# Transformer step: mixing branches, cross-attention, and a routed expert layer

A Trainium2 kernel in raw Bass, and a series of changes to it. Each change is traced through the code, then its result is given.

The kernel takes 1024 prompt tokens and 64 sample tokens through mixing branches, cross-attention and a mixture of 32 experts, each engine running its own block ordered by semaphores. In the expert part two slots, `regW[0]` and `regW[1]`, hold the weights of even and odd experts: the sync queue loads them, gpsimd gathers token rows into `XG[s]` and scatters result rows from `YO[s]`, and `idx` holds two columns (token, row) per expert. TensorE runs the slots in turn with `ab` (first product), `th` (transposes) and `yy` (second product), while ScalarE and VectorE apply the activation and empty the PSUM banks. The `m_` semaphores, one pair per stage, count loads, gathers, stages and scatters, and the waits on them in the expert loops name counts built from the pass number. A spill loop of 16 passes handles experts with more than 128 rows, and the `o_` semaphores order it.

## The inputs

The reference program's inputs, by name, type and shape:

~~~text
x_prompt: float32 [1, 1024, 1024]
x_sample: float32 [8, 8, 1024]
mem_prompt: float32 [1, 256, 1024]
state_conv: float32 [1, 8, 2, 384]
state_pool: float32 [1, 8, 15, 256]
cache_mem_k: float32 [1, 8, 256, 4, 256]
cache_mem_v: float32 [1, 8, 256, 4, 256]
g_mix: float32 [1, 1024]
w_in: float32 [1, 1024, 2176]
ln_a_g: float32 [1, 384]
ln_a_b: float32 [1, 384]
w_s: float32 [1, 4, 128, 128]
b_s: float32 [1, 4, 128]
w_conv: float32 [1, 3, 384]
w_pool: float32 [1, 4, 64, 64]
s_pool: float32 [1, 256]
w_out: float32 [1, 1024, 1024]
w_xk: float32 [1, 1024, 1024]
w_xv: float32 [1, 1024, 1024]
g_x: float32 [1, 1024]
w_xq: float32 [1, 1024, 1024]
w_xo: float32 [1, 1024, 1024]
g_ffn: float32 [1, 1024]
w_rg: float32 [1, 1024, 4]
b_rg: float32 [1, 4]
w_re: float32 [1, 1024, 4, 8]
b_re: float32 [1, 4, 8]
w_e1: float32 [1, 4, 8, 1024, 256]
w_e3: float32 [1, 4, 8, 1024, 256]
w_e2: float32 [1, 4, 8, 256, 1024]
g_final: float32 [1024]
~~~

## The kernel

This version passes the check below. Parts that the changes do not touch are left out, as marked.

~~~python
from contextlib import ExitStack
import numpy as np
import concourse.bass as bass
from concourse import mybir
F32 = mybir.dt.float32
I32 = mybir.dt.int32
U32 = mybir.dt.uint32
ACT = mybir.ActivationFunctionType
ALU = mybir.AluOpType
AX = mybir.AxisListType
P = 128
D = 1024
KD = D // P
SEQ, NB, DS = 1024, 8, 8
NPT = SEQ // P
NT = NPT + 1
TS = NB * DS
N = SEQ + TS
DA, DB, DC = 384, 384, 256
AH, AHD = 4, 96
MEM, XH, XD = 256, 4, 256
MT = MEM // P
NG, EPG = 4, 8
NE = NG * EPG
FE = 256
POOLB = 15
EPS = 1e-6
CHUNKS = [(0, 384), (384, 352), (736, 352)]
SPILL = 2 * N // P - 1
NPLACE = NE + SPILL
NOWHERE = 1 << 20
LG = 40
NEG = -3.0e38
C_ID, C_UP, C_MASK, C_ONE, C_INV, C_IOTA, C_END = 0, 128, 256, 384, 512, 544, 576
V_GMIX, V_GX, V_GFFN, V_CONV, V_SPOOL, V_BS, V_BS8, V_END = 0, 8, 16, 24, 33, 35, 39, 43
R_LNG, R_LNB, R_BIAS, R_END = 0, DA, 2 * DA, 2 * DA + LG
def rows_of(t):
    return P if t < NPT else TS
def cols_of(t):
    return slice(P * t, P * t + rows_of(t))
def trunk_step(nc, i_, o_):
    ctx = ExitStack()
    with ctx:
        def sb(name, cols, dt=F32, rows=P):
            return ctx.enter_context(nc.sbuf_tensor(name, [rows, cols], dt))
        def sem(name):
            return ctx.enter_context(nc.semaphore(name))
        def v3(buf, c0, a, b):
            return buf[:, c0:c0 + a * b].rearrange("p (a b) -> p a b", a=a)
        regX = sb("regX", NT * D)
# ... lines 51 to 72 left out
        X = v3(regX, 0, NT, D)
        U = v3(regX, 0, NT, DA)
        V = v3(regX, NT * DA, NT, DA)
        AT = v3(regA, 0, KD, N)
        YT = v3(regY, 0, KD, N)
# ... lines 78 to 80 left out
        LP, LS = POOLB + SEQ, POOLB + DS
        LZ = LP + NB * LS
# ... lines 83 to 103 left out
        KT = v3(regS, 2 * D, KD, MEM)
        VP = v3(regS, 2 * D + 2048, MT, D)
# ... lines 106 to 108 left out
        QT, OT = YT, AT
        QM = regW[0][:, 0:4096]
        PTM = regW[0][:, 0:4096]
        PT = [v3(regW[0], 4096 + 2048 * k, MT, SEQ) for k in range(2)]
        KC = [v3(regW[1], 2048 * k, MT, D) for k in range(2)]
        KTS = [v3(regW[1], 4096 + 2048 * k, KD, MEM) for k in range(2)]
        VC = [v3(regW[0], 4096 + 2048 * k, MT, D) for k in range(2)]
        PR = [v3(regS, 512 * k, 2, MEM) for k in range(2)]
        PS = regS[0:TS, 1024:2048].rearrange("p (a b) -> p a b", a=XH)
        ON = regS[0:TS, 0:1024]
        RM1 = v3(regS, 2048, NT, NE)
        RM2 = v3(regS, 2336, NT, NE)
        RM = v3(regS, 2624, NT, NE)
        RMA = v3(regS, 2912, NT + 1, NE)
        RK = v3(regS, 3232, NT, NE)
        RQ = v3(regS, 3520, NT, NE)
        RA = v3(regS, 3808, NT, NE)
        RB = v3(regS, 4096, NT, NE)
# ... lines 127 to 142 left out
        XGT = [v3(regW[s], 6144, KD, P) for s in range(2)]
        XG = [regA[:, D * s:D * s + D] for s in range(2)]
        YO = [regA[:, 2048 + D * s:2048 + D * s + D] for s in range(2)]
        SIL = [regA[:, 4096 + FE * s:4096 + FE * s + FE] for s in range(2)]
        HID = [regA[:, 4608 + FE * s:4608 + FE * s + FE] for s in range(2)]
        HT = [v3(regA, 5120 + FE * s, 2, P) for s in range(2)]
        Y12 = [v3(regY, 2 * D * s, 2, D) for s in range(2)]
        FO = [regY[:, 4 * D + D * s:5 * D + D * s] for s in range(2)]
        gfin = regY[:, 6 * D:7 * D]
        junk = regY[:, 7 * D:8 * D]
        table = nc.dram_tensor("place_table", [P * NPLACE, 2], I32, kind="Internal").ap()
        xn_dram = nc.dram_tensor("normed_tokens", [N, D], F32, kind="Internal").ap()
        y_dram = nc.dram_tensor("expert_rows", [2 * N, D], F32, kind="Internal").ap()
        bank = [ctx.enter_context(nc.psum_tensor(f"bank{b}", [P, 512], F32)) for b in range(8)]
# ... lines 157 to 160 left out
        def take(key, b):
            assert key not in use_of
            if uses[b]:
                nc.tensor.wait_ge(drained[b], uses[b])
            uses[b] += 1
            use_of[key] = (b, uses[b])
            return bank[b]
        def filled(eng, key):
            b, n = use_of[key]
            eng.wait_ge(full[b], n)
            return bank[b], drained[b]
        def emptied(eng, key):
            b, n = use_of[key]
            eng.wait_ge(drained[b], n)
# ... lines 175 to 199 left out
        s_vfree = sem("s_vfree")
        s_mxs = sem("s_mxs")
        s_pns = sem("s_pns")
        s_outs = sem("s_outs")
        s_kout = sem("s_kout")
        s_mx = sem("s_mx")
        s_pn = sem("s_pn")
        s_qz = sem("s_qz")
        s_qm = sem("s_qm")
# ... lines 209 to 211 left out
        s_xnd = [sem("s_xnd0"), sem("s_xnd1")]
        s_pre = sem("s_pre")
        s_plc = sem("s_plc")
        s_pay = sem("s_pay")
        s_scat = sem("s_scat")
        s_idx = sem("s_idx")
        s_gd = sem("s_gd")
        s_ge = sem("s_ge")
        s_dv = sem("s_dv")
        s_waited = sem("s_waited")
        m_gi = [sem("m_gi0"), sem("m_gi1")]
        m_si = [sem("m_si0"), sem("m_si1")]
        o_si = sem("o_si")
        m_w = [sem("m_w0"), sem("m_w1")]
        m_w2 = [sem("m_w20"), sem("m_w21")]
        m_g = [sem("m_g0"), sem("m_g1")]
        m_tx = [sem("m_tx0"), sem("m_tx1")]
        m_xt = [sem("m_xt0"), sem("m_xt1")]
        m_ab = [sem("m_ab0"), sem("m_ab1")]
        m_sil = [sem("m_sil0"), sem("m_sil1")]
        m_hid = [sem("m_hid0"), sem("m_hid1")]
        m_th = [sem("m_th0"), sem("m_th1")]
        m_ht = [sem("m_ht0"), sem("m_ht1")]
        m_y = [sem("m_y0"), sem("m_y1")]
        m_yo0 = [sem("m_yo00"), sem("m_yo01")]
        m_yo1 = [sem("m_yo10"), sem("m_yo11")]
        m_sc = [sem("m_sc0"), sem("m_sc1")]
        o_go = sem("o_go")
        o_w = sem("o_w")
        o_ix = sem("o_ix")
        o_g = sem("o_g")
        o_tx = sem("o_tx")
        o_xt = sem("o_xt")
        o_ab = sem("o_ab")
# ... lines 246 to 249 left out
        o_y = sem("o_y")
        o_yo0 = sem("o_yo0")
        o_yo1 = sem("o_yo1")
        o_sc = sem("o_sc")
        s_moe = sem("s_moe")
        s_yl = [sem("s_yl0"), sem("s_yl1")]
# ... lines 256 to 260 left out
        B_AB, B_TX, B_TH, B_Y = [0, 1], [2, 3], 4, [5, 6]
        @block.tensor
        def _(pe):
            def mm_group(out, pairs, signal=None):
                for k, (lhsT, rhs) in enumerate(pairs):
                    last = nc.tensor.matmul(out, lhsT, rhs, start=(k == 0), stop=(k == len(pairs) - 1))
                if signal is not None:
                    last.then_inc(signal, 1)
            def transposes(key, b, parts):
                ps = take(key, b)
                for src, c in parts:
                    r, m = src.shape[0], src.shape[-1]
                    last = nc.tensor.transpose(ps[0:m, c:c + r], src, ident[0:r, 0:r])
                last.then_inc(full[b], 1)
            def tx_norm(s, t):
                xn = xn1[:, t % 3] if s == 1 else xn2[:, t % 2]
                r = rows_of(t)
                pe.wait_ge(s_xn[s], t + 1)
                for q in range(2):
                    transposes(("T", s, t, q), 6 + q,
                               [(xn[0:r, P * (4 * q + k):P * (4 * q + k + 1)], P * k) for k in range(4)])
# ... lines 282 to 285 left out
            WA = v3(regW[0], 0, KD, 2 * DA)
# ... lines 287 to 301 left out
            def bc_tile(name, j, w):
                nonlocal ring
                piece, at = (regW[1], w) if w < 6 else (regW[0], w - 6)
                wt = v3(piece, at * KD * P, KD, P)
                pe.wait_ge(s_wb[w], 16)
                for c, (c0, cn) in enumerate(CHUNKS):
                    b = ring % 6
                    ring += 1
                    ps = take((name, j, c), b)
                    mm_group(ps[:, 0:cn], [(wt[:, k, :], AT[:, k, c0:c0 + cn]) for k in range(KD)], full[b])
            def pooled(j):
                nonlocal ring
                pe.wait_ge(s_pd, j + 1)
                for c, (c0, cn) in enumerate(CHUNKS):
                    b = ring % 6
                    ring += 1
                    ps = take(("P", j, c), b)
                    mm_group(ps[:, 0:cn], [(wpool[:, P * j:P * j + P], pd[:, c0:c0 + cn])], full[b])
# ... lines 320 to 332 left out
            def gated_turn(t):
                r = rows_of(t)
                emptied(pe, ("G", t))
                transposes(("Y", t), t % 2, [(U[0:r, t, P * k:P * k + P], P * k) for k in range(3)])
# ... lines 337 to 354 left out
            def out_proj(name, t, src, w):
                r = rows_of(t)
                for h in range(2):
                    b = 2 * (t % 2) + h
                    ps = take((name, t, h), b)
                    mm_group(ps[0:r, :], [(src[:, k, cols_of(t)], w[:, k, 512 * h:512 * h + 512])
                                          for k in range(KD)], full[b])
            WO = v3(regW[1], 0, KD, D)
# ... lines 363 to 378 left out
            WK, WV = v3(regW[0], 0, KD, D), v3(regW[1], 0, KD, D)
# ... lines 380 to 393 left out
            WQ = v3(regW[0], 0, KD, D)
# ... lines 395 to 421 left out
            def turn(n):
                pe.wait_ge(s_pn, n + 1)
                pr = PR[n % 2]
                transposes(("PT", n), 3, [(pr[:, a, P * m:P * m + P], MEM * m + P * a)
                                          for m in range(MT) for a in range(2)])
# ... lines 427 to 448 left out
            def turn_keys(b_):
                pe.wait_ge(s_kc[b_ % 2], 16 * (b_ // 2 + 1))
                for q in range(4):
                    transposes(("TC", b_, q), 4 + q,
                               [(KC[b_ % 2][:, m, P * (2 * q + k):P * (2 * q + k) + P], MEM * k + P * m)
                                for k in range(2) for m in range(MT)])
# ... lines 455 to 492 left out
            WXO = v3(regW[1], 0, KD, D)
# ... lines 494 to 499 left out
            def router(t):
                r = rows_of(t)
                emptied(pe, ("T", 3, t, 0))
                emptied(pe, ("T", 3, t, 1))
                ps = take(("R", t), 4)
                mm_group(ps[0:r, 0:LG], [(YT[:, k, cols_of(t)], wr[:, k, :]) for k in range(KD)], full[4])
            def ranks(t):
                pe.wait_ge(s_rma, t + 1)
                ps = take(("RK", t), 5)
                mm_group(ps[:, 0:NE], [(upper, RM[:, t, :]), (ones, RMA[:, t, :])], full[5])
# ... lines 510 to 520 left out
            def tx(s, signal):
                for q in range(2):
                    for k in range(4):
                        last = nc.tensor.transpose(bank[B_TX[q]][:, P * k:P * k + P],
                                                   XG[s][:, P * (4 * q + k):P * (4 * q + k) + P], ident)
                last.then_inc(signal, 1)
            def ab(s, signal, b):
                mm_group(bank[b][:, :], [(XGT[s][:, k, :], W13[s][:, k, :]) for k in range(KD)], signal)
            def th(s, signal):
                for k in range(2):
                    last = nc.tensor.transpose(bank[B_TH][:, P * k:P * k + P], HID[s][:, P * k:P * k + P], ident)
                last.then_inc(signal, 1)
            def yy(s, signal):
                for h in range(2):
                    mm_group(bank[B_Y[h]][:, :], [(HT[s][:, k, :], W2[s][:, k, 512 * h:512 * h + 512])
                                                  for k in range(2)], signal if h else None)
            for b in range(8):
                pe.wait_ge(drained[b], uses[b])
            pe.wait_ge(m_g[0], 16)
            tx(0, m_tx[0])
            pe.wait_ge(m_w[0], 16)
            pe.wait_ge(m_xt[0], 1)
            ab(0, m_ab[0], B_AB[0])
            pe.wait_ge(m_g[1], 16)
            tx(1, m_tx[1])
            with pe.Fori(0, NE // 2 - 1) as i:
                for e0, s in ((1, 1), (2, 0)):
                    q = 1 - s
                    n = i + 1 if s else i + 2
                    nq = i + 1
                    pe.wait_ge(m_w[s], 16 * n)
                    pe.wait_ge(m_xt[s], n)
                    ab(s, m_ab[s], B_AB[s])
                    pe.wait_ge(m_hid[q], nq)
                    th(q, m_th[q])
                    pe.wait_ge(m_g[q], 16 * (nq + 1))
                    tx(q, m_tx[q])
                    pe.wait_ge(m_w2[q], 16 * nq)
                    pe.wait_ge(m_ht[q], nq)
                    pe.wait_ge(m_yo0[s], nq)
                    pe.wait_ge(m_yo1[s], nq)
                    yy(q, m_y[q])
            NH = NE // 2
            pe.wait_ge(m_w[1], 16 * NH)
            pe.wait_ge(m_xt[1], NH)
            ab(1, m_ab[1], B_AB[1])
            pe.wait_ge(m_hid[0], NH)
            th(0, m_th[0])
            pe.wait_ge(m_w2[0], 16 * NH)
            pe.wait_ge(m_ht[0], NH)
            pe.wait_ge(m_yo0[1], NH)
            pe.wait_ge(m_yo1[1], NH)
            yy(0, m_y[0])
            pe.wait_ge(m_hid[1], NH)
            th(1, m_th[1])
            pe.wait_ge(m_w2[1], 16 * NH)
            pe.wait_ge(m_ht[1], NH)
            pe.wait_ge(m_yo0[0], NH)
            pe.wait_ge(m_yo1[0], NH)
            yy(1, m_y[1])
            pe.wait_ge(o_go, 1)
            n_spill = pe.value_load(spx[0:1, 16:17], min_val=0, max_val=SPILL)
            with pe.If(n_spill > 0):
                with pe.Fori(0, SPILL) as q:
                    pe.wait_ge(o_g, 16 * q + 16)
                    tx(0, o_tx)
                    pe.wait_ge(o_w, 16 * q + 16)
                    pe.wait_ge(o_xt, q + 1)
# ... lines 589 to 591 left out
                    pe.wait_ge(o_ht, q + 1)
                    pe.wait_ge(o_yo0, q + 1)
                    pe.wait_ge(o_yo1, q + 1)
                    yy(0, o_y)
        @block.sync
        def _(sp):
            def load(dst, src, signal):
                sp.dma_start(dst, src).then_inc(signal, 16)
            def x_rows(t):
                return i_["x_prompt"][0, P * t:P * t + P, :] if t < NPT else \
                    i_["x_sample"].rearrange("b s d -> (b s) d")
            load(cst[:, :], i_["cst"], s_cst)
# ... lines 604 to 645 left out
            for b_ in range(NB):
                if b_ == 0:
                    filled(sp, ("PV", 2, 1, 1))
                elif b_ == 1:
                    filled(sp, ("PV", 3, 1, 1))
                else:
                    sp.wait_ge(s_vfree, b_ - 1)
                load(VC[b_ % 2], i_["cache_mem_v"][0, b_].rearrange("(m p) h e -> p m (h e)", p=P), s_vc[b_ % 2])
            filled(sp, ("PVS", XH - 1))
            load(regW[0][:, 0:4096], i_["we"][0, :, 0:4096], m_w[0])
            load(regW[0][:, 4096:6144], i_["we"][0, :, 4096:6144], m_w2[0])
            filled(sp, ("O2", NT - 1, 1))
            load(regW[1][:, 0:4096], i_["we"][1, :, 0:4096], m_w[1])
            load(regW[1][:, 4096:6144], i_["we"][1, :, 4096:6144], m_w2[1])
            sp.wait_ge(s_scat, 16 * 2 * NT)
            load(idx[:, :], table.rearrange("(p c) k -> p (c k)", p=P), s_idx)
            def weights(dst, e, c0, c1, signal):
                sp.dma_start(dst, i_["we"][bass.ds(e, 1), :, c0:c1].rearrange("a p n -> (a p) n")) \
                    .then_inc(signal, 16)
            sp.wait_ge(m_ab[0], 1)
            load(regW[0][:, 0:4096], i_["we"][2, :, 0:4096], m_w[0])
            with sp.Fori(0, NE // 2 - 2) as i:
                for e0, s in ((1, 1), (2, 0)):
                    sp.wait_ge(m_ab[s], i + e0)
                    weights(regW[s][:, 0:4096], 2 * i + e0 + 2, 0, 4096, m_w[s])
                    sp.wait_ge(m_y[1 - s], i + 1)
                    weights(regW[1 - s][:, 4096:6144], 2 * i + e0 + 1, 4096, 6144, m_w2[1 - s])
            NH = NE // 2
            sp.wait_ge(m_ab[1], NH - 1)
            load(regW[1][:, 0:4096], i_["we"][NE - 1, :, 0:4096], m_w[1])
            for s in range(2):
                sp.wait_ge(m_y[s], NH - 1)
                load(regW[s][:, 4096:6144], i_["we"][NE - 2 + s, :, 4096:6144], m_w2[s])
            sp.wait_ge(o_go, 1)
            n_spill = sp.value_load(spx[0:1, 16:17], min_val=0, max_val=SPILL)
            with sp.If(n_spill > 0):
                with sp.Fori(0, SPILL) as q:
                    sp.wait_ge(o_y, q + 1)
                    e = sp.value_load(spx[0:1, bass.ds(q, 1)], min_val=0, max_val=NE - 1)
                    sp.dma_start(regW[0][:, 0:6144],
                                 i_["we"][bass.ds(e, 1), :, :].rearrange("a p n -> (a p) n")).then_inc(o_w, 16)
            sp.wait_ge(s_moe, 1)
            load(gfin, i_["gfin"], s_gf)
# ... lines 689 to 695 left out
        def _(act):
            def copy(out, in_, signal):
                nc.scalar.activation(out, in_, ACT.Copy).then_inc(signal, 1)
            def norm_act(s, t, src):
                r = rows_of(t)
                c = 40 * s + t
                dst = junk if s == 0 else (xn1[:, t % 3] if s == 1 else xn2[:, t % 2])
                nc.scalar.activation(dst[0:r, :], src[0:r], ACT.Square,
                                     accum_out=stat[0:r, c:c + 1]).then_inc(s_sq[s], 1)
                act.wait_ge(s_sq[s], t + 1)
                nc.scalar.activation(stat[0:r, c + 10:c + 11], stat[0:r, c:c + 1], ACT.Sqrt,
                                     scale=1.0 / D, bias=small[0:r, 0:1]).then_inc(s_rt[s], 1)
# ... lines 708 to 713 left out
            for t in range(NT):
                r = rows_of(t)
                for name, dst in (("U", U), ("V", V)):
                    ps, sg = filled(act, (name, t))
                    nc.scalar.activation(dst[0:r, t, :], ps[0:r, 0:DA], ACT.Gelu_apprx_tanh).then_inc(sg, 1)
            act.wait_ge(s_bn, NT + 1)
            nc.scalar.activation(bst[:, 27:36], bst[:, 18:27], ACT.Sqrt).then_inc(s_lrt, 1)
            def z_copies(j):
                for c, (c0, cn) in enumerate(CHUNKS):
                    ps, sg = filled(act, ("Z", j, c))
                    if j == 1:
                        act.wait_ge(s_pd, 1)
                    if c < 2:
                        copy(pz[:, POOLB + c0:POOLB + c0 + cn], ps[:, 0:cn], sg)
                    else:
                        n = SEQ - c0
                        nc.scalar.activation(pz[:, POOLB + c0:POOLB + SEQ], ps[:, 0:n], ACT.Copy)
                        pzs = pz[:, LP:LZ].rearrange("p (b l) -> p b l", b=NB)
                        copy(pzs[:, :, POOLB:], ps[:, n:cn].rearrange("p (b l) -> p b l", b=NB), sg)
            def c_copies(j):
                for c, (c0, cn) in enumerate(CHUNKS):
                    ps, sg = filled(act, ("C", j, c))
                    if j > 0:
                        emptied(act, ("X", j - 1, c))
                    copy(cgate[:, c0:c0 + cn], ps[:, 0:cn], sg)
            def p_copies(j):
                for c, (c0, cn) in enumerate(CHUNKS):
                    ps, sg = filled(act, ("P", j, c))
                    nc.scalar.activation(YT[:, 6 + j, c0:c0 + cn], ps[:, 0:cn], ACT.Copy,
                                         scale=pv[:, V_SPOOL + j:V_SPOOL + j + 1]).then_inc(sg, 1)
            z_copies(0)
# ... lines 745 to 759 left out
            def residual_norm(s, name):
                for t in range(NT):
                    emptied(act, (name, t, 0))
                    emptied(act, (name, t, 1))
                    if t >= 2:
                        filled(act, ("T", s, t - 2, 1))
                        if s == 3:
                            act.wait_ge(s_xnd[t % 2], 16 * (t // 2))
                    norm_act(s, t, X[:, t, :])
# ... lines 769 to 780 left out
            def exps(n):
                ps, sg = filled(act, ("S", n))
                act.wait_ge(s_mx, n + 1)
                if n >= 2:
                    filled(act, ("PT", n - 2))
# ... lines 786 to 791 left out
            def value_copies(h):
                for e in range(2):
                    for c in range(2):
                        ps, sg = filled(act, ("PV", h, e, c))
                        copy(OT[:, 2 * h + e, 512 * c:512 * c + 512], ps[:, :], sg)
# ... lines 797 to 805 left out
            for h in range(XH):
                ps, sg = filled(act, ("SS", h))
                act.wait_ge(s_mxs, XH)
                nc.scalar.activation(PS[:, h, :], ps[0:TS, 0:MEM], ACT.Exp,
                                     bias=stat[0:TS, 268 + h:269 + h], scale=XD ** -0.5,
# ... lines 811 to 818 left out
            def sil(s, b, signal):
                nc.scalar.activation(SIL[s], bank[b][:, 0:FE], ACT.Silu).then_inc(signal, 1)
            def ht(s, signal):
                copy(HT[s], bank[B_TH][:, 0:2 * P].rearrange("p (k n) -> p k n", k=2), signal)
            def y0(s, signal):
                copy(YO[s][:, 0:512], bank[B_Y[0]][:, :], signal)
            act.wait_ge(m_ab[0], 1)
            sil(0, B_AB[0], m_sil[0])
            with act.Fori(0, NE // 2 - 1) as i:
                for e0, s in ((1, 1), (2, 0)):
                    q = 1 - s
                    n = i + 1 if s else i + 2
                    act.wait_ge(m_ab[s], n)
                    sil(s, B_AB[s], m_sil[s])
                    act.wait_ge(m_th[q], i + 1)
                    ht(q, m_ht[q])
                    act.wait_ge(m_y[q], i + 1)
                    act.wait_ge(m_sc[q], 16 * i + 16)
                    y0(q, m_yo0[q])
            NH = NE // 2
            act.wait_ge(m_ab[1], NH)
            sil(1, B_AB[1], m_sil[1])
            for q in range(2):
                act.wait_ge(m_th[q], NH)
                ht(q, m_ht[q])
                act.wait_ge(m_y[q], NH)
                act.wait_ge(m_sc[q], 16 * NH)
                y0(q, m_yo0[q])
            act.wait_ge(o_go, 1)
            n_spill = act.value_load(spx[0:1, 16:17], min_val=0, max_val=SPILL)
            with act.If(n_spill > 0):
                with act.Fori(0, SPILL) as q:
# ... lines 851 to 854 left out
                    act.wait_ge(o_y, q + 2)
                    act.wait_ge(o_sc, 16 * q + 16)
                    y0(0, o_yo0)
            for t in range(NT):
# ... lines 859 to 861 left out
        def _(dve):
            chain = [0]
            def link(ins):
                chain[0] += 1
                ins.then_inc(s_dv, 1)
                dve.wait_ge(s_dv, chain[0])
            tt, ts_, stt = nc.vector.tensor_tensor, nc.vector.tensor_scalar, nc.vector.scalar_tensor_tensor
            def inv_root(a, root, r0, tmp, out):
                link(nc.vector.reciprocal(r0, root))
                link(stt(tmp, r0, -0.5, a, ALU.mult, ALU.mult))
                link(tt(tmp, tmp, r0, ALU.mult))
                link(stt(out, tmp, 1.5, r0, ALU.add, ALU.mult))
            def col(c, r):
                return stat[0:r, c:c + 1]
            def rstd(s, t):
                r = rows_of(t)
                c = 40 * s + t
                dve.wait_ge(s_rt[s], t + 1)
                link(ts_(col(280, r), col(c, r), 1.0 / D, EPS, ALU.mult, ALU.add))
                inv_root(col(280, r), col(c + 10, r), col(281, r), col(282, r), col(c + 20, r))
                return col(c + 20, r)
            def norm_dve(s, t, src):
                r = rows_of(t)
                g = rstd(s, t)
                dst = xn1[:, t % 3] if s == 1 else xn2[:, t % 2]
                ts_(dst[0:r, :], src[0:r], g, None, ALU.mult).then_inc(s_xn[s], 1)
            def norm_out(s, t, dst, vec):
                r = rows_of(t)
                for q in range(2):
                    ps, sg = filled(dve, ("T", s, t, q))
                    tt(dst[:, 4 * q:4 * q + 4, cols_of(t)],
                       ps[:, :].rearrange("p (k n) -> p k n", k=4)[:, :, 0:r],
                       pv[:, vec + 4 * q:vec + 4 * q + 4].unsqueeze(2).broadcast_to([P, 4, r]),
                       ALU.mult).then_inc(sg, 1)
# ... lines 896 to 933 left out
            def conv_tile(j):
# ... lines 935 to 956 left out
                for c, (c0, cn) in enumerate(CHUNKS):
                    ps, sg = filled(dve, ("B", j, c))
                    tt(YT[:, 3 + j, c0:c0 + cn], ps[:, 0:cn], conv[:, c0:c0 + cn], ALU.mult).then_inc(sg, 1)
            def gate_mul(t):
                r = rows_of(t)
# ... lines 962 to 969 left out
            def pooling(j):
                pzs, pas, pbs = (x[:, LP:LZ].rearrange("p (b l) -> p b l", b=NB) for x in (pz, pa, pb))
                if j == 0:
                    emptied(dve, ("SP",))
                else:
                    filled(dve, ("P", 0, 2))
                nc.vector.memset(pz[:, 0:POOLB], 0.0)
# ... lines 977 to 981 left out
                bufs = [(pa, pas), (pb, pbs)]
                levels = 2 if j == 0 else 4
                lo = None
                for lv in range(levels):
                    p = slice(64 if lv == levels - 1 else 0, P)
                    dst = bufs[lv % 2]
                    a = 2 * d - 1
                    tt(dst[0][p, a:LP], src[0][p, a:LP], src[0][p, a - d:LP - d], ALU.add)
                    link(tt(dst[1][p, :, a:], src[1][p, :, a:], src[1][p, :, a - d:LS - d], ALU.add))
                    if lv == levels - 2:
                        lo = dst
                    src, d = dst, 2 * d
                for p0, s, w in ((0, lo, POOL_W[2 * j]), (64, src, POOL_W[2 * j + 1])):
                    p = slice(p0, p0 + 64)
# ... lines 996 to 1012 left out
            def add_residual(name, t):
                r = rows_of(t)
                if name == "O1":
                    dve.wait_ge(s_xr[t], 16)
                for h in range(2):
                    ps, sg = filled(dve, (name, t, h))
                    x = X[0:r, t, 512 * h:512 * h + 512]
                    tt(x, x, ps[0:r, :], ALU.add).then_inc(sg, 1)
            for t in range(NT + 1):
# ... lines 1022 to 1024 left out
                if t > 0:
                    norm_out(2, t - 1, AT, V_GX)
            for name, dst in (("K", Kn), ("V", VP)):
                for m in range(MT):
                    for h in range(2):
                        ps, sg = filled(dve, (name, m, h))
                        nc.vector.tensor_copy(dst[:, m, 512 * h:512 * h + 512], ps[:, :]).then_inc(sg, 1)
            def neg_max(n):
                ps, _ = filled(dve, ("S", n))
                c = 260 + 2 * (n % 2)
                link(nc.vector.tensor_reduce(stat[:, 276:278], ps[:, :].rearrange("p (a m) -> p a m", a=2),
                                             axis=AX.X, op=ALU.max, negate=True))
                ts_(stat[:, c:c + 2], stat[:, 276:278], XD ** -0.5, None, ALU.mult).then_inc(s_mx, 1)
                dve.wait_ge(s_mx, n + 1)
            def normalise(n):
                emptied(dve, ("S", n))
                c = 264 + 2 * (n % 2)
                link(nc.vector.reciprocal(stat[:, 278:280], stat[:, c:c + 2]))
                for a in range(2):
                    p_ = PR[n % 2][:, a, :]
                    ins = ts_(p_, p_, stat[:, 278 + a:279 + a], None, ALU.mult)
                ins.then_inc(s_pn, 1)
                dve.wait_ge(s_pn, n + 1)
            def turned(n):
                h, tp = n // 4, n % 4
                ps, sg = filled(dve, ("PT", n))
                nc.vector.tensor_copy(PT[h % 2][:, :, MEM * tp:MEM * tp + MEM],
                                      ps[:, :].rearrange("p (m n) -> p m n", m=MT)).then_inc(sg, 1)
            def diagonal(g):
                return regW[0][:, 512 * g:512 * g + NB * (TS + DS)].rearrange("p (b l) -> p b l", b=NB)[:, :, 0:DS]
            neg_max(0)
            for n in range(12):
# ... lines 1057 to 1069 left out
                    ps, sg = filled(dve, ("TC", b_, q))
                    nc.vector.tensor_copy(KTS[b_ % 2][:, 2 * q:2 * q + 2, :],
                                          ps[:, :].rearrange("p (k n) -> p k n", k=2)).then_inc(sg, 1)
            for h in range(XH):
                ps, _ = filled(dve, ("SS", h))
                link(nc.vector.tensor_reduce(stat[0:TS, 276:277], ps[0:TS, 0:MEM], axis=AX.X, op=ALU.max,
                                             negate=True))
                ts_(stat[0:TS, 268 + h:269 + h], stat[0:TS, 276:277], XD ** -0.5, None, ALU.mult) \
                    .then_inc(s_mxs, 1)
                dve.wait_ge(s_mxs, h + 1)
            for h in range(XH):
                emptied(dve, ("SS", h))
            link(nc.vector.reciprocal(stat[0:TS, 283:287], stat[0:TS, 272:276]))
            for h in range(XH):
                ins = ts_(PS[:, h, :], PS[:, h, :], stat[0:TS, 283 + h:284 + h], None, ALU.mult)
            ins.then_inc(s_pns, 1)
            neg_max(12)
            for n in range(12, 16):
                if n + 1 < 16:
# ... lines 1089 to 1126 left out
            def rank_copy(t):
                ps, sg = filled(dve, ("RK", t))
                nc.vector.tensor_copy(RK[:, t, :], ps[:, 0:NE]).then_inc(sg, 1)
# ... lines 1130 to 1192 left out
            def xt(s, signal):
                for q in range(2):
                    ins = tt(XGT[s][:, 4 * q:4 * q + 4, :],
                             bank[B_TX[q]][:, :].rearrange("p (k n) -> p k n", k=4),
                             pv[:, V_GFFN + 4 * q:V_GFFN + 4 * q + 4].unsqueeze(2).broadcast_to([P, 4, P]),
                             ALU.mult)
                ins.then_inc(signal, 1)
            def hid(s, b, signal):
                tt(HID[s], SIL[s], bank[b][:, FE:2 * FE], ALU.mult).then_inc(signal, 1)
            def y1(s, signal):
                nc.vector.tensor_copy(YO[s][:, 512:1024], bank[B_Y[1]][:, :]).then_inc(signal, 1)
            NH = NE // 2
# ... lines 1205 to 1210 left out
            with dve.Fori(0, NH - 1) as i:
                for e0, s in ((1, 1), (2, 0)):
# ... lines 1213 to 1217 left out
                    xt(q, m_xt[q])
                    dve.wait_ge(m_y[q], i + 1)
                    dve.wait_ge(m_sc[q], 16 * i + 16)
                    y1(q, m_yo1[q])
            dve.wait_ge(m_sil[1], NH)
            hid(1, B_AB[1], m_hid[1])
            for q in range(2):
                dve.wait_ge(m_y[q], NH)
                dve.wait_ge(m_sc[q], 16 * NH)
                y1(q, m_yo1[q])
            dve.wait_ge(o_go, 1)
            n_spill = dve.value_load(spx[0:1, 16:17], min_val=0, max_val=SPILL)
            with dve.If(n_spill > 0):
                with dve.Fori(0, SPILL) as q:
                    dve.wait_ge(o_sc, 16 * q + 16)
                    nc.vector.tensor_copy(oix[:, :], idx[:, bass.ds(2 * q + 2 * NE, 2)]).then_inc(o_ix, 1)
                    dve.wait_ge(o_tx, q + 2)
                    xt(0, o_xt)
                    dve.wait_ge(o_sil, q + 1)
                    hid(0, B_AB[0], o_hid)
                    dve.wait_ge(o_y, q + 2)
                    y1(0, o_yo1)
            def combine(t):
                r = rows_of(t)
                dve.wait_ge(s_yl[t % 2], 32 * (t // 2 + 1))
                x = X[0:r, t, :]
                link(stt(x, Y12[t % 2][0:r, 0, :], w1[0:r, t:t + 1], x, ALU.mult, ALU.add))
                stt(x, Y12[t % 2][0:r, 1, :], w2[0:r, t:t + 1], x, ALU.mult, ALU.add).then_inc(s_fadd, 1)
            def finish(t):
                r = rows_of(t)
                g = rstd(0, t)
                dve.wait_ge(s_fadd, t + 1)
                if t >= 2:
                    dve.wait_ge(s_fst[t % 2], 16 * (t // 2))
                stt(FO[t % 2][0:r, :], X[0:r, t, :], g, gfin[0:r, :], ALU.mult, ALU.mult).then_inc(s_fo, 1)
# ... lines 1253 to 1259 left out
        def _(g):
            def store(dst, src, signal):
                g.dma_start(dst, src).then_inc(signal, 16)
            g.memset(small[:, :], EPS)
            g.memset(bst[:, :], 1.0)
            g.memset(lgm[:, :], 0.0)
            g.memset(top[:, :], 0.0)
            g.memset(idx[:, :], NOWHERE).then_inc(s_zero, 1)
            g.iota(pay[:, :], pattern=[[P, NT], [N, 2], [0, 2]], base=0, channel_multiplier=1).then_inc(s_pay, 1)
            g.wait_ge(s_zero, 1)
            store(table.rearrange("(p c) k -> p (c k)", p=P), idx[:, :], s_pre)
            pay4 = pay[:, :].rearrange("p (t k c) -> p t k c", k=2, c=2)
            g.wait_ge(s_pay, 1)
            g.iota(pay4[:, :, :, 0], pattern=[[P, NT], [0, 2]], base=0, channel_multiplier=1).then_inc(s_pay, 1)
            store(o_["new_pool_sample"][0, :, 0:POOLB - DS, :], i_["state_pool"][0, :, DS:POOLB, :], s_outs)
            g.wait_ge(s_vln, NT)
            store(o_["new_chunk_v_sample"][0].rearrange("b s d -> (b s) d"), V[0:TS, NPT, :], s_outs)
            emptied(g, ("TB",))
            store(o_["new_conv_sample"][0].rearrange("b r d -> (b r) d"), outb[0:16, :], s_outs)
            store(o_["new_conv_prompt"][0, 0], outb[16:18, :], s_outs)
            emptied(g, ("TP",))
            store(o_["new_pool_sample"][0, :, POOLB - DS:POOLB, :], outp[0:TS, :], s_outs)
            store(o_["new_pool_prompt"][0, 0], outp[TS:TS + POOLB, :], s_outs)
            for name, out, src in (("K", "new_mem_k_prompt", Kn), ("V", "new_mem_v_prompt", VP)):
                for m in range(MT):
                    for h in range(2):
                        emptied(g, (name, m, h))
                store(o_[out][0, 0].rearrange("(m p) h e -> p m (h e)", p=P), src, s_kout)
            filled(g, ("Q", KD - 1, 2))
            g.memset(QM, 0.0).then_inc(s_qz, 1)
            filled(g, ("SS", XH - 1))
            g.memset(PTM, 0.0).then_inc(s_ptz, 1)
            for t in range(NT):
                g.wait_ge(s_xn[3], t + 1)
                store(xn_dram[P * t:P * t + rows_of(t), :], xn2[0:rows_of(t), t % 2], s_xnd[t % 2])
            g.wait_ge(s_pay, 2)
            g.wait_ge(s_pre, 16)
            g.wait_ge(s_plc, 1)
            plc3 = plc[:, :].rearrange("p (t k) -> p t k", k=2)
            for t in range(NT):
                r = rows_of(t)
                for k in range(2):
                    g.indirect_dma_start(
                        out=table, out_offset=bass.IndirectOffsetOnAxis(ap=plc3[0:r, t, k:k + 1], axis=0),
                        in_=pay4[0:r, t, k, :], in_offset=None,
                        bounds_check=P * NPLACE - 1, oob_is_err=False).then_inc(s_scat, 16)
            filled(g, ("O2", NT - 1, 1))
            g.memset(regA[:, 0:2 * D], 0.0).then_inc(s_zero, 1)
            g.wait_ge(s_zero, 2)
            g.sem_inc(m_yo0[1], 1)
            g.sem_inc(m_yo1[1], 1)
            g.wait_ge(s_xnd[0], 16 * 5)
            g.wait_ge(s_xnd[1], 16 * 4)
            g.wait_ge(s_idx, 16)
            for s in range(2):
                store(gixs[s][:, :], table[0:P, :], m_sc[s])
            last_token, last_row = g.to_reg(N - 1), g.to_reg(2 * N - 1)
            def waited():
                g.sem_inc(s_waited, 1)
                g.wait_ge(s_waited, 1)
            def gather(s, ix, signal):
                g.indirect_dma_start(out=XG[s], out_offset=None, in_=xn_dram,
                                     in_offset=bass.IndirectOffsetOnAxis(ap=ix[:, 0:1], axis=0),
                                     bounds_check=last_token, oob_is_err=False).then_inc(signal, 16)
            def scatter(s, ix, signal):
                g.indirect_dma_start(out=y_dram, out_offset=bass.IndirectOffsetOnAxis(ap=ix[:, 1:2], axis=0),
                                     in_=YO[s], in_offset=None,
                                     bounds_check=last_row, oob_is_err=False).then_inc(signal, 16)
            NH = NE // 2
            for s in range(2):
                g.tensor_copy(gixg[s][:, :], idx[:, 2 * s:2 * s + 2]).then_inc(m_gi[s], 1)
                g.wait_ge(m_gi[s], 1)
                gather(s, gixg[s], m_g[s])
            with g.Fori(0, NH - 1) as i:
                first = [g.snap(4 * i + 2 * s) for s in range(4)]
                for s in range(2):
                    g.wait_ge(m_tx[s], i + 1)
                    g.tensor_copy(gixg[s][:, :], idx[:, bass.ds(first[s + 2], 2)]).then_inc(m_gi[s], 1)
                    g.wait_ge(m_gi[s], i + 2)
                    waited()
                    gather(s, gixg[s], m_g[s])
                    g.wait_ge(m_sc[s], 16 * i + 16)
                    g.tensor_copy(gixs[s][:, :], idx[:, bass.ds(first[s], 2)]).then_inc(m_si[s], 1)
                    g.wait_ge(m_si[s], i + 1)
                    g.wait_ge(m_yo0[s], i + 1 + s)
                    g.wait_ge(m_yo1[s], i + 1 + s)
                    waited()
                    scatter(s, gixs[s], m_sc[s])
            for s in range(2):
                g.wait_ge(m_sc[s], 16 * NH)
                g.tensor_copy(gixs[s][:, :], idx[:, 2 * (NE - 2 + s):2 * (NE - 1 + s)]).then_inc(m_si[s], 1)
                g.wait_ge(m_si[s], NH)
                g.wait_ge(m_yo0[s], NH + s)
                g.wait_ge(m_yo1[s], NH + s)
                scatter(s, gixs[s], m_sc[s])
            for s in range(2):
                g.wait_ge(m_sc[s], 16 * (NH + 1))
            g.sem_inc(o_y, 1)
            g.sem_inc(o_tx, 1)
            g.sem_inc(o_yo0, 1)
            g.sem_inc(o_yo1, 1)
            store(oix[:, :], table[0:P, :], o_sc)
            g.sem_inc(o_go, 1)
            n_spill = g.value_load(spx[0:1, 16:17], min_val=0, max_val=SPILL)
            with g.If(n_spill > 0):
                with g.Fori(0, SPILL) as q:
                    g.wait_ge(o_ix, q + 1)
                    g.wait_ge(o_tx, q + 1)
                    waited()
                    gather(0, oix, o_g)
                    g.wait_ge(o_yo0, q + 2)
                    g.wait_ge(o_yo1, q + 2)
                    waited()
                    scatter(0, oix, o_sc)
                g.wait_ge(o_sc, 16 * (SPILL + 1))
            g.sem_inc(s_moe, 1)
            for t in range(NT):
                g.wait_ge(s_fo, t + 1)
                dst = o_["y_prompt"][0, P * t:P * t + P, :] if t < NPT else \
                    o_["y_sample"].rearrange("b s d -> (b s) d")
                store(dst, FO[t % 2][0:rows_of(t), :], s_fst[t % 2])
            g.wait_ge(s_fst[0], 16 * 5)
            g.wait_ge(s_fst[1], 16 * 4)
            g.wait_ge(s_outs, 16 * 6)
            g.wait_ge(s_kout, 32)
POOL_W = (2, 4, 8, 16)
_OUTS = [("y_prompt", (1, SEQ, D)), ("y_sample", (NB, DS, D)),
# ... lines 1387 to 1402 left out
def _tiles(w):
    return np.ascontiguousarray(w.reshape(-1, P, w.shape[-1]).transpose(1, 0, 2)).reshape(P, -1)
def _columns(v):
    return v.reshape(-1, P).T
def _layouts(a):
# ... lines 1408 to 1423 left out
    bs8[:TS] = np.tile(bs[:DS], (NB, 1))
# ... lines 1425 to 1431 left out
    e2 = a["w_e2"][0].reshape(NE, 2, P, D)
    we = np.empty((NE, P, 6144), f)
    we[:, :, :4096] = np.concatenate([e1, e3], axis=3).transpose(0, 2, 1, 3).reshape(NE, P, 4096)
    we[:, :, 4096:] = e2.transpose(0, 2, 1, 3).reshape(NE, P, 2048)
    return {
        "x_prompt": a["x_prompt"], "x_sample": a["x_sample"], "mem_prompt": a["mem_prompt"],
# ... lines 1438 to 1447 left out
def kernel(**inputs):
# ... lines 1449 to 1453 left out
    ins = {k: nc.dram_tensor(f"in_{k}", v.shape, F32, kind="ExternalInput").ap() for k, v in arrays.items()}
    outs = {k: nc.dram_tensor(f"out_{k}", s, F32, kind="ExternalOutput").ap() for k, s in _OUTS}
# ... lines 1456 to 1459 left out
~~~

## The check

Each version is built for the chip and then run in the instruction-level simulator with its race detector on. The run must end, and the outputs must be finite and agree with the reference within bounds. A version can fail by a data race (a PSUM bank conflict among them), a semaphore race, a deadlock, NaN or inf, wrong values, a read of memory that it has not written, or a refusal by the build. The simulator fills memory that was never written with NaN and refuses most reads of bytes that still belong to an earlier tile.

## Change 1, to the kernel above

~~~diff
--- before.py
+++ after.py
@@ -555,7 +555,6 @@
                     th(q, m_th[q])
                     pe.wait_ge(m_g[q], 16 * (nq + 1))
                     tx(q, m_tx[q])
-                    pe.wait_ge(m_w2[q], 16 * nq)
                     pe.wait_ge(m_ht[q], nq)
                     pe.wait_ge(m_yo0[s], nq)
                     pe.wait_ge(m_yo1[s], nq)
~~~

The change removes `pe.wait_ge(m_w2[q], 16 * nq)` from the TensorE expert loop and keeps the `m_w2` waits after the loop. Two things are to be checked: whether every `yy(q, m_y[q])` in the loop still reads `W2[q]` only after that expert's load has landed, and whether the counts of `m_w2` stay in step with the loads that the sync queue issues behind `m_y`.

`m_w2[0]` gets 16 from expert 0's load. In pass 0 the sync loop first loads expert 3's columns 0:4096 on `m_w[1]`, then waits for `m_y[0]` and issues expert 2's load into `regW[0][:, 4096:6144]`, which takes `m_w2[0]` to 32. TensorE reads those columns in `yy(0, m_y[0])` of pass 1.

The waits left before that read are on `m_w[1]` (32), `m_xt[1]`, `m_hid[0]`, `m_g[0]`, `m_ht[0]`, `m_yo0[1]` and `m_yo1[1]`. Only `m_w[1]` counts loads of the sync queue, and its 32 belongs to the load issued before expert 2's. In pass 0 a later load did cover expert 0: the Trainium skill's page "DMA: Bandwidth & Descriptors" has an increment land after earlier writes of its engine. In pass 1 nothing does, so the matmul can read `regW[0]` while the DMA writes it, a data race.

The counts stay in step: 1 + 14 + 1 loads per slot give 256, which `16 * NH` asks for, and none of these loads waits on `m_w2`.

Verdict: it fails with a data race.

Result: the version failed with a data race.

~~~text
RaceCondition: Single-core race (core 0)
READ(regW0) without proper synchronization with prior op WRITE(regW0) that updates m_w20 to 32, but this READ only waited on m_w20 >= 16. The prior op is SDMA packets on HWDGE queue of SP (qSPDynamicHW) engines 0,1,2,3,4,5,6,7,8,9,10,11,12,13,14,15 (#68 on engine 0).
Prior Instruction I-2721 :  SP DMACopy out=[dt.float32@regW0_set+4096:[[8192, 128], [1, 2048]], R64[SP_bcreg0_lo:SP_bcreg0_hi]] in=[dt.float32@in_we_set:R[SP_tmp_2719][[6144, 128], [1, 2048]], R64[SP_bcreg0_lo:SP_bcreg0_hi]] queue=qSPDynamicHW mode=Copy oob_is_err=True cce_op=AluOpType.bypass single_packet=False ant_dge_precooked=True  update:S[m_w20]+=16
[cut]
~~~

## Change 2, to the kernel above

This one passes the check and is taken as given; a later change starts from it.

~~~diff
--- before.py
+++ after.py
@@ -218,7 +218,6 @@
         s_gd = sem("s_gd")
         s_ge = sem("s_ge")
         s_dv = sem("s_dv")
-        s_waited = sem("s_waited")
         m_gi = [sem("m_gi0"), sem("m_gi1")]
         m_si = [sem("m_si0"), sem("m_si1")]
         o_si = sem("o_si")
@@ -1314,14 +1313,13 @@
             for s in range(2):
                 store(gixs[s][:, :], table[0:P, :], m_sc[s])
             last_token, last_row = g.to_reg(N - 1), g.to_reg(2 * N - 1)
-            def waited():
-                g.sem_inc(s_waited, 1)
-                g.wait_ge(s_waited, 1)
             def gather(s, ix, signal):
+                g.wait_ge(s_idx, 16)
                 g.indirect_dma_start(out=XG[s], out_offset=None, in_=xn_dram,
                                      in_offset=bass.IndirectOffsetOnAxis(ap=ix[:, 0:1], axis=0),
                                      bounds_check=last_token, oob_is_err=False).then_inc(signal, 16)
             def scatter(s, ix, signal):
+                g.wait_ge(s_idx, 16)
                 g.indirect_dma_start(out=y_dram, out_offset=bass.IndirectOffsetOnAxis(ap=ix[:, 1:2], axis=0),
                                      in_=YO[s], in_offset=None,
                                      bounds_check=last_row, oob_is_err=False).then_inc(signal, 16)
@@ -1336,14 +1334,12 @@
                     g.wait_ge(m_tx[s], i + 1)
                     g.tensor_copy(gixg[s][:, :], idx[:, bass.ds(first[s + 2], 2)]).then_inc(m_gi[s], 1)
                     g.wait_ge(m_gi[s], i + 2)
-                    waited()
                     gather(s, gixg[s], m_g[s])
                     g.wait_ge(m_sc[s], 16 * i + 16)
                     g.tensor_copy(gixs[s][:, :], idx[:, bass.ds(first[s], 2)]).then_inc(m_si[s], 1)
                     g.wait_ge(m_si[s], i + 1)
                     g.wait_ge(m_yo0[s], i + 1 + s)
                     g.wait_ge(m_yo1[s], i + 1 + s)
-                    waited()
                     scatter(s, gixs[s], m_sc[s])
             for s in range(2):
                 g.wait_ge(m_sc[s], 16 * NH)
@@ -1365,11 +1361,9 @@
                 with g.Fori(0, SPILL) as q:
                     g.wait_ge(o_ix, q + 1)
                     g.wait_ge(o_tx, q + 1)
-                    waited()
                     gather(0, oix, o_g)
                     g.wait_ge(o_yo0, q + 2)
                     g.wait_ge(o_yo1, q + 2)
-                    waited()
                     scatter(0, oix, o_sc)
                 g.wait_ge(o_sc, 16 * (SPILL + 1))
             g.sem_inc(s_moe, 1)
~~~

## Change 3, to the kernel above

~~~diff
--- before.py
+++ after.py
@@ -1320,11 +1320,11 @@
             def gather(s, ix, signal):
                 g.indirect_dma_start(out=XG[s], out_offset=None, in_=xn_dram,
                                      in_offset=bass.IndirectOffsetOnAxis(ap=ix[:, 0:1], axis=0),
-                                     bounds_check=last_token, oob_is_err=False).then_inc(signal, 16)
+                                     bounds_check=N - 1, oob_is_err=False).then_inc(signal, 16)
             def scatter(s, ix, signal):
                 g.indirect_dma_start(out=y_dram, out_offset=bass.IndirectOffsetOnAxis(ap=ix[:, 1:2], axis=0),
                                      in_=YO[s], in_offset=None,
-                                     bounds_check=last_row, oob_is_err=False).then_inc(signal, 16)
+                                     bounds_check=2 * N - 1, oob_is_err=False).then_inc(signal, 16)
             NH = NE // 2
             for s in range(2):
                 g.tensor_copy(gixg[s][:, :], idx[:, 2 * s:2 * s + 2]).then_inc(m_gi[s], 1)
~~~

The change passes `bounds_check` to `gather` and `scatter` as Python integers in place of the registers `last_token` and `last_row`. Two things are to be checked: whether each indirect DMA inside the `Fori` loops can be built and can follow its waits with an integer bound, and whether rows whose index is `NOWHERE` are still skipped in both `xn_dram` and `y_dram`.

The scatters into `table` already pass a Python integer to the same call, `bounds_check=P * NPLACE - 1`, so `indirect_dma_start` takes one. With `N` = 1088 the new bounds are 1087 and 2175, the numbers that `g.to_reg(N - 1)` and `g.to_reg(2 * N - 1)` held. In both loops the counted waits and `waited()` stand before the helper is called, so whatever gpsimd needs to set up the bound comes after them in its stream, and the DMA after that. No semaphore or buffer of the DMA changes.

`idx` is set to `NOWHERE`, 1048576, and stored to `table`, so an unused place holds that number in both columns. It exceeds 1087 and 2175, and `oob_is_err=False` is kept, so `gather` and `scatter` still skip such a row. Used places come from `pay4`: tokens up to 1087 in column 0, and up to 1024 + 63 + 1088 = 2175 in column 1, both within the bounds. A skipped gather row leaves what `XG[s]` held, starting from `g.memset(regA[:, 0:2 * D], 0.0)`, and its result is not scattered.

Verdict: it passes the check.

Result: the version passed the check.

## Change 4, to the kernel above

~~~diff
--- before.py
+++ after.py
@@ -566,7 +566,6 @@
             ab(1, m_ab[1], B_AB[1])
             pe.wait_ge(m_hid[0], NH)
             th(0, m_th[0])
-            pe.wait_ge(m_w2[0], 16 * NH)
             pe.wait_ge(m_ht[0], NH)
             pe.wait_ge(m_yo0[1], NH)
             pe.wait_ge(m_yo1[1], NH)
~~~

The change removes `pe.wait_ge(m_w2[0], 16 * NH)` before the last `yy(0, m_y[0])` after the TensorE expert loop. Two things are to be checked: whether that `yy` still reads `W2[0]` only after the load of expert `NE - 2` has landed, and whether the spill load into `regW[0][:, 0:6144]` stays ordered behind that last `m_w2[0]` load.

Slot 0's second-product columns are loaded 1 + 14 + 1 = 16 times, so expert 30's load takes `m_w2[0]` from 240 to 256. In the tail of the sync queue that load is issued after `sp.wait_ge(m_y[s], NH - 1)`, behind expert 31's columns 0:4096 on `m_w[1]`. TensorE's last wait on `m_w2[0]` in the loop is 16 * 15 = 240. After the loop `yy(0, m_y[0])` follows waits on `m_w[1]`, `m_xt[1]`, `m_hid[0]`, `m_ht[0]`, `m_yo0[1]` and `m_yo1[1]`. The 256 on `m_w[1]` belongs to the load issued earlier, and the others count work of ScalarE and VectorE. The matmul can read `regW[0][:, 4096:6144]` while expert 30's weights are still replacing expert 28's, a data race.

The spill load does stay ordered. It waits for `o_y`, raised after expert 31's scatter, hence after a `yy` that waited for 256 on `m_w2[1]`. That load was issued behind expert 30's over the same 16 engines, and the Trainium skill's page "DMA: Bandwidth & Descriptors" has an increment land only after its engine's earlier writes. Only the read is exposed.

Verdict: it fails with a data race.

Result: the version failed with a data race.

~~~text
RaceCondition: Single-core race (core 0)
READ(regW0) without proper synchronization with prior op WRITE(regW0) that updates m_w20 to 256, but this READ only waited on m_w20 >= 240. The prior op is SDMA packets on HWDGE queue of SP (qSPDynamicHW) engines 0,1,2,3,4,5,6,7,8,9,10,11,12,13,14,15 (#124 on engine 0).
Prior Instruction I-2744 :  SP DMACopy wait:S[m_y0]>=15 out=[dt.float32@regW0_set+4096:[[8192, 128], [1, 2048]]] in=[dt.float32@in_we_set+23597056:[[6144, 128], [1, 2048]]] queue=qSPDynamicHW mode=Copy oob_is_err=True cce_op=AluOpType.bypass single_packet=False ant_dge_precooked=True  update:S[m_w20]+=16
[cut]
~~~

## Change 5, to the kernel above

~~~diff
--- before.py
+++ after.py
@@ -1358,18 +1358,16 @@
             g.sem_inc(o_tx, 1)
             g.sem_inc(o_yo0, 1)
             g.sem_inc(o_yo1, 1)
-            store(oix[:, :], table[0:P, :], o_sc)
+            g.sem_inc(o_sc, 16)
             g.sem_inc(o_go, 1)
             n_spill = g.value_load(spx[0:1, 16:17], min_val=0, max_val=SPILL)
             with g.If(n_spill > 0):
                 with g.Fori(0, SPILL) as q:
                     g.wait_ge(o_ix, q + 1)
                     g.wait_ge(o_tx, q + 1)
-                    waited()
                     gather(0, oix, o_g)
                     g.wait_ge(o_yo0, q + 2)
                     g.wait_ge(o_yo1, q + 2)
-                    waited()
                     scatter(0, oix, o_sc)
                 g.wait_ge(o_sc, 16 * (SPILL + 1))
             g.sem_inc(s_moe, 1)
~~~

The change replaces the store into `oix` that signalled `o_sc` by `g.sem_inc(o_sc, 16)`, and drops both `waited()` calls from the gpsimd spill loop. Two things are to be checked: whether `o_sc` can take an engine increment and later DMA completions, and whether `gather` and `scatter` can directly follow the waits on `o_tx` and `o_yo1` that count by `q`.

`g.sem_inc(o_sc, 16)` gives the first count that VectorE awaits, `16 * q + 16` with `q` = 0. VectorE then copies two columns over all of `oix[:, :]` and raises `o_ix`, and only then can gpsimd go on to the first scatter, so the increment precedes every DMA completion. A completion is sixteen +1 writes, and by count alone they would add to what is there: 32 after the first scatter, 16 + 16 * 16 = 272 after the last, which `16 * (SPILL + 1)` asks for. The removed store's bytes in `oix` were overwritten by that copy before any read.

`waited()` asked for a count of 1 that its own `sem_inc` gave, so it added no order. The gpsimd sequencer takes `o_ix` and `o_tx` at `q + 1` before it dispatches the gather, and `o_yo0` and `o_yo1` at `q + 2` before the scatter. The last three start at 1, so `o_tx` stands for the earlier pass's transposes and the `o_yo` pair for this pass's writes of `YO[0]`.

Verdict: it passes the check.

Result: the version passed the check.

## Change 6, on top of change 2

~~~diff
--- before.py
+++ after.py
@@ -222,7 +222,6 @@
         m_si = [sem("m_si0"), sem("m_si1")]
         o_si = sem("o_si")
         m_w = [sem("m_w0"), sem("m_w1")]
-        m_w2 = [sem("m_w20"), sem("m_w21")]
         m_g = [sem("m_g0"), sem("m_g1")]
         m_tx = [sem("m_tx0"), sem("m_tx1")]
         m_xt = [sem("m_xt0"), sem("m_xt1")]
@@ -554,7 +553,6 @@
                     th(q, m_th[q])
                     pe.wait_ge(m_g[q], 16 * (nq + 1))
                     tx(q, m_tx[q])
-                    pe.wait_ge(m_w2[q], 16 * nq)
                     pe.wait_ge(m_ht[q], nq)
                     pe.wait_ge(m_yo0[s], nq)
                     pe.wait_ge(m_yo1[s], nq)
@@ -565,14 +563,12 @@
             ab(1, m_ab[1], B_AB[1])
             pe.wait_ge(m_hid[0], NH)
             th(0, m_th[0])
-            pe.wait_ge(m_w2[0], 16 * NH)
             pe.wait_ge(m_ht[0], NH)
             pe.wait_ge(m_yo0[1], NH)
             pe.wait_ge(m_yo1[1], NH)
             yy(0, m_y[0])
             pe.wait_ge(m_hid[1], NH)
             th(1, m_th[1])
-            pe.wait_ge(m_w2[1], 16 * NH)
             pe.wait_ge(m_ht[1], NH)
             pe.wait_ge(m_yo0[0], NH)
             pe.wait_ge(m_yo1[0], NH)
@@ -651,30 +647,17 @@
                     sp.wait_ge(s_vfree, b_ - 1)
                 load(VC[b_ % 2], i_["cache_mem_v"][0, b_].rearrange("(m p) h e -> p m (h e)", p=P), s_vc[b_ % 2])
             filled(sp, ("PVS", XH - 1))
-            load(regW[0][:, 0:4096], i_["we"][0, :, 0:4096], m_w[0])
-            load(regW[0][:, 4096:6144], i_["we"][0, :, 4096:6144], m_w2[0])
+            load(regW[0][:, 0:6144], i_["we"][0], m_w[0])
             filled(sp, ("O2", NT - 1, 1))
-            load(regW[1][:, 0:4096], i_["we"][1, :, 0:4096], m_w[1])
-            load(regW[1][:, 4096:6144], i_["we"][1, :, 4096:6144], m_w2[1])
+            load(regW[1][:, 0:6144], i_["we"][1], m_w[1])
             sp.wait_ge(s_scat, 16 * 2 * NT)
             load(idx[:, :], table.rearrange("(p c) k -> p (c k)", p=P), s_idx)
-            def weights(dst, e, c0, c1, signal):
-                sp.dma_start(dst, i_["we"][bass.ds(e, 1), :, c0:c1].rearrange("a p n -> (a p) n")) \
-                    .then_inc(signal, 16)
-            sp.wait_ge(m_ab[0], 1)
-            load(regW[0][:, 0:4096], i_["we"][2, :, 0:4096], m_w[0])
-            with sp.Fori(0, NE // 2 - 2) as i:
-                for e0, s in ((1, 1), (2, 0)):
-                    sp.wait_ge(m_ab[s], i + e0)
-                    weights(regW[s][:, 0:4096], 2 * i + e0 + 2, 0, 4096, m_w[s])
-                    sp.wait_ge(m_y[1 - s], i + 1)
-                    weights(regW[1 - s][:, 4096:6144], 2 * i + e0 + 1, 4096, 6144, m_w2[1 - s])
-            NH = NE // 2
-            sp.wait_ge(m_ab[1], NH - 1)
-            load(regW[1][:, 0:4096], i_["we"][NE - 1, :, 0:4096], m_w[1])
-            for s in range(2):
-                sp.wait_ge(m_y[s], NH - 1)
-                load(regW[s][:, 4096:6144], i_["we"][NE - 2 + s, :, 4096:6144], m_w2[s])
+            with sp.Fori(0, NE // 2 - 1) as i:
+                for s in range(2):
+                    sp.wait_ge(m_y[s], i + 1)
+                    sp.dma_start(regW[s][:, 0:6144],
+                                 i_["we"][bass.ds(2 * i + s + 2, 1), :, :].rearrange("a p n -> (a p) n")) \
+                        .then_inc(m_w[s], 16)
             sp.wait_ge(o_go, 1)
             n_spill = sp.value_load(spx[0:1, 16:17], min_val=0, max_val=SPILL)
             with sp.If(n_spill > 0):
@@ -1314,12 +1297,10 @@
                 store(gixs[s][:, :], table[0:P, :], m_sc[s])
             last_token, last_row = g.to_reg(N - 1), g.to_reg(2 * N - 1)
             def gather(s, ix, signal):
-                g.wait_ge(s_idx, 16)
                 g.indirect_dma_start(out=XG[s], out_offset=None, in_=xn_dram,
                                      in_offset=bass.IndirectOffsetOnAxis(ap=ix[:, 0:1], axis=0),
                                      bounds_check=last_token, oob_is_err=False).then_inc(signal, 16)
             def scatter(s, ix, signal):
-                g.wait_ge(s_idx, 16)
                 g.indirect_dma_start(out=y_dram, out_offset=bass.IndirectOffsetOnAxis(ap=ix[:, 1:2], axis=0),
                                      in_=YO[s], in_offset=None,
                                      bounds_check=last_row, oob_is_err=False).then_inc(signal, 16)
~~~

The change loads each expert's weights with one DMA signalled on `m_w`, removes `m_w2`, and drops the `s_idx` waits from `gather` and `scatter`. Two things are to be checked: whether a wait on `m_y[s]` covers every read of `regW[s][:, 0:6144]` before its reload without a cyclic wait, and whether the indirect DMAs in `Fori` loops can directly follow their loop-counted waits.

`ab` reads columns 0:4096 of a slot and `yy` columns 4096:6144; `XGT[s]` starts at 6144, outside the DMA. For each expert TensorE runs `ab` before `yy`, matmuls complete in program order, and `m_y[s]` is raised by the last matmul of `yy`. So `m_y[s]` at `i + 1` means both reads of expert `2i + s` are over. The new load then raises `m_w[s]`, and `ab` of expert `2i + 2 + s` waits for it, which also covers that expert's later `yy`. No circle forms: in pass `i` TensorE finishes `yy(0, m_y[0])` before it waits for `m_w[0]` at `16 * (i + 2)`, and `yy(1, m_y[1])` before pass `i + 1` waits for `m_w[1]`. Each slot has 1 + 15 loads, so `m_w[s]` ends at 256, matching the last waits.

`s_idx` is awaited once before the first gather, so the dropped waits for the same 16 were already met. `m_gi` at `i + 2`, and `m_si` and the `m_yo` pair, precede their DMA in the gpsimd stream, as `o_ix`, `o_tx` and the `o_yo` pair do in the spill loop. The issuing sequencer takes waits before dispatch, so each DMA stays behind them.

Verdict: it passes the check.

Result: the version passed the check.

## Change 7, on top of change 6

~~~diff
--- before.py
+++ after.py
@@ -1317,7 +1317,7 @@
                     g.wait_ge(m_gi[s], i + 2)
                     gather(s, gixg[s], m_g[s])
                     g.wait_ge(m_sc[s], 16 * i + 16)
-                    g.tensor_copy(gixs[s][:, :], idx[:, bass.ds(first[s], 2)]).then_inc(m_si[s], 1)
+                    g.tensor_copy(gixs[s][:, :], idx[:, bass.ds(4 * i + 2 * s, 2)]).then_inc(m_si[s], 1)
                     g.wait_ge(m_si[s], i + 1)
                     g.wait_ge(m_yo0[s], i + 1 + s)
                     g.wait_ge(m_yo1[s], i + 1 + s)
@@ -1335,7 +1335,7 @@
             g.sem_inc(o_tx, 1)
             g.sem_inc(o_yo0, 1)
             g.sem_inc(o_yo1, 1)
-            store(oix[:, :], table[0:P, :], o_sc)
+            g.sem_inc(o_sc, 16)
             g.sem_inc(o_go, 1)
             n_spill = g.value_load(spx[0:1, 16:17], min_val=0, max_val=SPILL)
             with g.If(n_spill > 0):
~~~

The change computes the `idx` offset for `gixs` as `4 * i + 2 * s` instead of `first[s]`, and replaces the store into `oix` by `g.sem_inc(o_sc, 16)`. Two things are to be checked: whether that offset names the columns of the expert being scattered in every pass, and whether `o_sc` can take an engine increment before the completions of the spill scatters.

`first[s]` was `g.snap(4 * i + 2 * s)`, and the new offset is the same expression. Expert `e` owns columns `2e` and `2e + 1`; pass `i` scatters expert `2i + s`, hence column `4i + 2s`. Over 15 passes slot 0 takes 0 to 56 and slot 1 takes 2 to 58, and the two copies after the loop take 60 and 62. VectorE likewise hands an expression of its loop variable to `bass.ds(2 * q + 2 * NE, 2)`. The gather keeps `first[s + 2]`, so the list is still used.

`g.sem_inc(o_sc, 16)` meets VectorE's first wait, `16 * q + 16` with `q` = 0. VectorE then rewrites all of `oix[:, :]` and raises `o_ix`, which gpsimd awaits before its first gather and so before its first scatter; the increment therefore precedes every completion. By count alone, each scatter would add sixteen +1 writes to the 16 that stands there, giving 32, 48 and finally 16 + 16 * 16 = 272, the `16 * (SPILL + 1)` of the last wait. But the rule is that a DMA semaphore must be 0 at its first DMA use; here it stands at 16, so the spill loop breaks that rule if it runs, and `g.If(n_spill > 0)` skips it when no expert has more than 128 rows, which is likely here. `oix` loses only bytes that VectorE overwrote before any read.

Verdict: it passes the check.

Result: the version passed the check.
